# A change to a kernel

A Trainium2 kernel in raw Bass. Each change is traced through the code before it is run; then its result is given, and at the end why.

## The inputs

From the reference program:

~~~python
D_MODEL = 1024
BATCH = 1
SEQ = 256
DEPTH = 2
CTX_LEN = 256
GRID_W = 64
FOURIER_WIDTH = D_MODEL // 4
FOURIER_GROUPS = 4
FOURIER_GROUP_DIM = FOURIER_WIDTH // FOURIER_GROUPS
POOL_WINDOWS = (2, 4, 8, 16)
POOL_WIDTH = D_MODEL // 4
POOL_GROUP_DIM = POOL_WIDTH // len(POOL_WINDOWS)
HEAD_DIM = 64
Q_WIDTH = D_MODEL // 2
N_HEADS = Q_WIDTH // HEAD_DIM
N_KV_HEADS = N_HEADS // 4
GQA_GROUP = N_HEADS // N_KV_HEADS
KV_WIDTH = N_KV_HEADS * HEAD_DIM
ROPE_THETA = 10000.0
ROPE_AX_FREQS = HEAD_DIM // 4
Q_BLOCK = 128
N_BRANCHES = 3
OFF_P = FOURIER_WIDTH
OFF_Q = OFF_P + POOL_WIDTH
OFF_K = OFF_Q + Q_WIDTH
OFF_V = OFF_K + KV_WIDTH
OFF_G = OFF_V + KV_WIDTH
IN_COLS = OFF_G + N_BRANCHES * D_MODEL
PEER_HEADS = 8
PEER_KEYS = 128
PEER_EXPERTS = PEER_KEYS * PEER_KEYS
PEER_TOPK = 16
PEER_KEY_DIM = 128
PEER_QDIM = 2 * PEER_KEY_DIM
PEER_CHUNK = 128
EPS = 1e-6
MIX_WIDTH = 2 * D_MODEL
BLOCK = 128
SWA_HEADS = (MIX_WIDTH // 4) // HEAD_DIM
SWA_WINDOW = 128
def setup_inputs(seed=0):
    out = dict(first_inputs(seed))
    for name, value in second_inputs(seed + 1).items():
        if name != "x":
            out[name + "_2"] = value
    return out
def setup_inputs(seed=0):
    import zlib
    import numpy as np
    out = dict(_drawn_inputs(seed))
    spreads = {}
    factors = {'ctx': 2.732,
     'norm_mix': 4.743,
     'pool_scale': 6.209,
     'q_norm': 8.0,
     'k_norm': 8.0,
     'norm_ffn': 3.415,
     'swa_sinks_2': 8.0,
     'ssm_norm_w_2': 3.658,
     'norm_xq_w_2': 8.0,
     'norm_mem_w_2': 8.0}
    for name, (base, spread) in spreads.items():
        noise = np.random.default_rng([zlib.crc32(name.encode()), seed]).standard_normal(out[name].shape)
        drawn = base * np.exp(spread * noise) if base else spread * noise
        out[name] = jnp.asarray(drawn.astype(out[name].dtype))
    for name, factor in factors.items():
        out[name] = (out[name] * factor).astype(out[name].dtype)
    return out
~~~

## The kernel

This version passes the check below. Parts that the changes do not touch are left out, as marked.

~~~python
from contextlib import ExitStack
from itertools import islice
import numpy as np
import concourse.bass as bass
from concourse import mybir
from concourse.alu_op_type import AluOpType as ALU
ACT = mybir.ActivationFunctionType
F32 = mybir.dt.float32
U32 = mybir.dt.uint32
I32 = mybir.dt.int32
AX = mybir.AxisListType.X
P = 128
DM = 1024
# ... lines 14 to 21 left out
TOPK = 16
PEER_HEADS = 8
PICKS = PEER_HEADS * TOPK
CANDIDATES = 4 * 16 + 12 * 4
EXPERTS = 128 * 128
ROWS = 10
# ... lines 28 to 31 left out
ADA_FIRST, ADA_BLOCKS = 4, 12
# ... lines 33 to 38 left out
        self.sem = nc.alloc_semaphore(name)
# ... lines 40 to 42 left out
    def one(self, by=1):
# ... lines 44 to 78 left out
    first = np.concatenate([tiled(c_len), tiled(s_len), c_ch, s_ch, pools, tiled(c1), tiled(s1)], 1)
# ... lines 80 to 87 left out
def build_kernel(nc, io, out):
# ... lines 89 to 92 left out
    stream = area("stream", 4 * DM).rearrange("p (t d) -> p t d", t=4)
# ... lines 94 to 114 left out
    psum = nc.alloc_psum_tensor("psum", [P, 8, 512], F32)
# ... lines 116 to 120 left out
    step_v, step_a = signal("step_v"), signal("step_a")
# ... lines 122 to 129 left out
    rows_used = signal("rows_used")
    pe_rows = signal("pe_rows")
# ... lines 132 to 141 left out
    def chain(eng, step, ins):
        ins.then_inc(*step.one())
        eng.wait_ge(*step.now())
# ... lines 145 to 152 left out
    def merge_jobs(part):
        jobs = [(cb, br) for cb in range(2) for br in range(3)]
        if part in ("first", "last"):
            return [(cb, br, True, True) for cb, br in jobs if (br == 2) == (part == "last")]
        if part == "kept":
            return [(cb, br, True, False) for cb, br in jobs if br == 2]
        if part == "late":
            return [(cb, br, False, True) for cb, br in jobs if br == 2]
        return [(cb, br, True, part == "all" or br < 2) for cb, br in jobs]
# ... lines 162 to 169 left out
    def plan_merge(l, part):
        for cb, br, gates, branches in merge_jobs(part):
# ... lines 172 to 190 left out
        for b in range(3):
            plan_block(("conv", l, b), w, W2_TOKEN_COLS + 512 * b, W2_TOKEN_COLS + 512 * b + 512)
        plan_block(("dt", l), w, W2_COLS - 16, W2_COLS)
        for b in W2_FIRST + W2_REST + W2_LAST:
            plan_block(("w_in2", l, b), w, 512 * b, min(512 * b + 512, W2_TOKEN_COLS))
        for half in range(2):
            for b in range(2):
                plan_block(("w_out2", l, b, half), io["w_out_2"][l][1024 * half:1024 * half + 1024, :],
                           512 * b, 512 * b + 512)
        plan_memory(l, ("w_mq_2", "w_mo_2"))
    def plan_memory(l, names):
        for name in names:
            for b in range(2):
                plan_block((name, l, b), io[name][l], 512 * b, 512 * b + 512)
    plan_ada()
    for _ in range(2):
        plan_w_in(0)
        if not guest_loads:
            plan_merge(0, "early")
            plan_merge(0, "late")
        else:
            n0 = len(plan)
            plan_merge(0, "first")
            branches_beside(n0, 0)
            plan_merge(0, "last")
        plan_out(0)
        if not guest_loads:
            first_guest = len(plan)
            guest_loads.add(first_guest)
    plan_w_in(1)
    n0 = len(plan)
    plan_merge(1, "first")
    branches_beside(n0, 1)
    plan_merge(1, "kept")
    guest_loads.update(range(first_guest, len(plan)))
    after_gathers = [(len(plan), 2)]
    plan_block(("w_in_kv", 1), io["w_in"][1], 1024, 1280)
    plan_merge(1, "late")
    plan_out(1)
    first_guest = len(plan)
    for l in range(DEPTH):
        plan_memory(l, ("w_mk_2", "w_mv_2"))
    guest_loads.update(range(first_guest, len(plan)))
    after_gathers.append((len(plan), 3))
    plan_second(0)
    plan_second(1)
    used = []
    landing = []
    slot_of = []
    last_user = []
    turn = 0
    in_slot = [None] * (RING + 2)
    for n_load, (_, _, load_parts) in enumerate(plan):
        if n_load in beside_ring:
            slot = beside_ring[n_load][0]
        else:
            turn = (turn + 1) % (2 if n_load in guest_loads else RING)
            slot = turn
        slot_of.append(slot)
        last_user.append(in_slot[slot])
        in_slot[slot] = n_load
        landed[slot].one(16 * len(load_parts))
        landing.append(landed[slot].now())
    memory_kv = nc.dram_tensor("memory_kv", (DEPTH, P, 2, 2048), F32).ap()
    gathers_done = [0]
    issued = [0]
    def gathers_ahead(n):
        return max([count for first, count in after_gathers if n >= first], default=0)
    def slot_view(n):
        key, cols, parts = plan[n]
        k = parts[0][2].shape[1]
        place = beside_ring[n][1] if n in beside_ring else lent if slot_of[n] == 2 else ring[:, slot_of[n] * SLOT:(slot_of[n] + 1) * SLOT]
        return place[:, 0:k * cols].rearrange("p (k n) -> p k n", k=k)
    def issue_loads(sp, small=iter(()), each=4):
        while issued[0] < len(plan):
            n = issued[0]
            before = last_user[n]
            if before is not None and before >= len(used):
                return
            if slot_of[n] == 2 and gathers_ahead(n):
# ... lines 271 to 277 stand in the diff
                sp.wait_ge(*lifted_free[beside_ring[n][2]])
            if before is not None:
                sp.wait_ge(*used[before])
            for p0, np_, src in plan[n][2]:
                sp.dma_start(slot_view(n)[p0:p0 + np_, :, :], src).then_inc(landed[slot_of[n]].sem, 16)
            issued[0] += 1
            for _ in range(each):
                next(small, None)
    def take(pe, key):
        n = len(used)
        assert plan[n][0] == key, (plan[n][0], key)
        pe.wait_ge(*landing[n])
        return slot_view(n)
    def release(signal_=None):
        used.append((signal_ or products).now())
    gather_count = [0]
    host = [None]
    def banks():
        return 6 if host[0] else 8
    def hosted():
        return host[0] and host[0].block
    def run_vector(vector, dve):
        for us in vector(dve) or ():
            us, n = us if isinstance(us, tuple) else (us, None)
            if host[0]:
                host[0].advance(dve, us)
                if n is not None:
                    host[0].mark(n)
    def whole(body):
        def run(eng):
            for _ in body(eng) or ():
                pass
        return run
    def run_stage(tensor=None, vector=None, scalar=None, sync=None):
        if hosted():
            return run_guest(host[0], tensor, vector, scalar, sync)
        if host[0]:
            return run_with_sums(host[0], tensor, vector, scalar, sync)
        with nc.Block(no_gpsimd_drain=True) as block:
            if tensor:
                block.tensor(whole(tensor))
            if vector:
                @block.vector
                def _(dve):
                    run_vector(vector, dve)
            if scalar:
                block.scalar(whole(scalar))
            @block.sync
            def _(sp):
                if sync:
                    sync(sp)
                issue_loads(sp)
    def run_with_sums(work, tensor, vector, scalar, sync):
        work.marks = [(0, work.row)]
        with nc.Block(no_gpsimd_drain=True) as block:
            @block.vector
            def _(dve):
                while work.row < work.target:
                    work.vector_sums(dve)
                if vector:
                    products.watch = work.mark
                    run_vector(vector, dve)
                    products.watch = None
            @block.tensor
            def _(pe):
                work.tensor_sums(pe, max(work.marks[0][1], work.target))
                for n in (tensor(pe) or () if tensor else ()):
                    work.tensor_sums(pe, work.rows_before(n) - (12 if work.row_pe < 8 else 4))
            @block.scalar
            def _(act):
                work.scalar_sums(act, work.target)
                for n in (scalar(act) or () if scalar else ()):
                    work.scalar_sums(act, work.rows_before(n))
                work.scalar_sums(act, work.row)
            @block.gpsimd
            def _(pool):
                work.pool_sums(pool)
            @block.sync
            def _(sp):
                if sync:
# ... lines 358 to 393 left out
    def setup_stage():
# ... lines 395 to 401 left out
        heights = [sum(n for _, n in pack) for pack in packs]
# ... lines 403 to 462 left out
    def load_inputs(sp):
        for t in range(2):
            sp.dma_start(stream[:, t, :], io["x"][0, t * P:t * P + P, :]).then_inc(*loaded.one(16))
            sp.dma_start(stream[:, 2 + t, :], io["ctx"][0, t * P:t * P + P, :]).then_inc(*loaded.one(16))
# ... lines 467 to 501 left out
    def gate_row(which, s):
        return gate_rows[:, (2 * which + s) * DM:(2 * which + s + 1) * DM]
# ... lines 504 to 510 left out
    def make_gain(dve, l, which, ns):
        m, name = ((1, "norm_mix"), (4, "norm_ffn"))[which]
        g = columns[:, where[name][0] + 8 * l:where[name][0] + 8 * l + 8]
        chain(dve, step_v, dve.scalar_tensor_tensor(
            out=gains[which][:, :, 0:ns], in0=mods_v[:, 8 * m:8 * m + 8, 0:ns], scalar=1.0,
# ... lines 516 to 552 left out
    class ModulationSums:
# ... lines 554 to 565 left out
        def firsts(self, row):
            return 8 * sum(n == 2 for n in self.width[:row // 8]) + (row % 8 if row < self.count and self.width[row // 8] == 2 else 0)
# ... lines 568 to 598 left out
        def vector_sums(self, dve):
            i, k = divmod(self.row, 8)
            if self.width[i] == 2:
                if k % 4 == 0:
                    self.await_load(dve, self.row)
                acc, w = self.partial(i, 0), self.weights(self.row)
                if k == 0:
                    self.await_place(dve, i)
                    dve.tensor_scalar(acc, w, cond[:, k, 0:1], None, ALU.mult).then_inc(self.first_steps.sem, 1)
                else:
                    dve.wait_ge(self.first_steps.sem, self.firsts(self.row))
                    dve.scalar_tensor_tensor(out=acc, in0=w, scalar=cond[:, k, 0:1], in1=acc, op0=ALU.mult, op1=ALU.add)\
# ... lines 611 to 626 left out
        def pool_sums(self, pool):
            while self.row_pool <= self.row:
# ... lines 629 to 633 left out
                if k:
# ... lines 635 to 637 left out
                    acc = self.partial(i, self.width[i] - 1)
                    pool.tensor_tensor(out=acc, in0=self.weights(self.row_pool), in1=acc, op=ALU.add)\
# ... lines 640 to 663 left out
    def gates_of(gate_list, row0=0):
# ... lines 665 to 677 left out
        def scalar(act):
            for q in range(len(gate_list) // 4):
                act.wait_ge(*products.at(4 * q + 4))
                w, s, k = gate_list[4 * q]
                act.copy(gate_row(w, s)[:, P * k:P * k + 512], psum[:, q, :]).then_inc(*read_a.one())
# ... lines 683 to 685 left out
    def rest_of_modulation(sums):
        open_stage()
        tensor, gates, scalar = gates_of(gate_entries(0, range(2)))
        def vector(dve):
            dve.wait_ge(sums.summed.sem, ADA_BLOCKS - ADA_FIRST)
# ... lines 691 to 696 left out
    def keep_second_modulation(dve, sums):
        dve.wait_ge(sums.summed.sem, len(sums.blocks))
# ... lines 699 to 702 left out
    def add_rest_of_second(dve, sums, j0, j1, count):
        dve.wait_ge(sums.summed.sem, count)
        raw = psum[:, 7, 0:96].rearrange("p (j s) -> p j s", s=2)
        chain(dve, step_v, dve.tensor_tensor(out=mods_v[:, j0:j1, 0:1], in0=raw[:, j0:j1, 0:1],
                                             in1=ada_bias(1, j0, j1, 1), op=ALU.add))
    def rest_of_second(sums, j0, j1, count):
        open_stage()
        def vector(dve):
            add_rest_of_second(dve, sums, j0, j1, count)
# ... lines 712 to 725 left out
    def first_gain(which, k, s):
        return norm_cols[:, 16 * which + 2 * k + s:16 * which + 2 * k + s + 1]
    def first_shift(which, k, s):
        j = (0 if which == 0 else 3) * 8 + k
        return mods[:, 2 * j + s:2 * j + s + 1]
    def inverse_root(dve, dst, sums, scratch, count):
        w = dst.shape[1]
        v, y, t = (scratch[:, w * i:w * i + w] for i in range(3))
        chain(dve, step_v, dve.tensor_scalar(v, sums, 1.0 / count, NORM_EPS, ALU.mult, ALU.add))
# ... lines 735 to 741 left out
    def norm_stage(tiles, gain, shift, place=None, sync=None):
        open_stage()
        n, nb = len(tiles), banks()
        def scalar(act):
            for i, t in enumerate(tiles):
                act.activation(mixed_v[:, t, :], stream[:, t, :], ACT.Square,
# ... lines 748 to 756 left out
        def vector(dve):
            for i0 in range(0, n, 2):
# ... lines 759 to 762 left out
                for t in tiles[i0:i0 + 2]:
                    dve.tensor_scalar(mixed_v[:, t, :], stream[:, t, :], stats[:, 16 + t:17 + t], None,
# ... lines 765 to 826 left out
    def raw_turn_stage(gain, sync=None):
        open_stage()
        def tensor(pe):
            for g in range(4):
                for q in range(4):
                    k = 4 * (g % 2) + q
                    mm = pe.transpose(psum[:, g, q * P:q * P + P], stream[:, g // 2, k * P:k * P + P], ident)
# ... lines 834 to 842 left out
        def scalar(act):
            for t in range(2):
                act.activation(mixed_v[:, t, :], stream[:, t, :], ACT.Square,
# ... lines 846 to 869 left out
    def linear_stage(jobs, beside=None, sync=None, ahead=None):
# ... lines 871 to 888 left out
        def tensor(pe):
            g = 0
            for job in jobs:
# ... lines 892 to 901 left out
                k_total = sum(w.shape[1] for w in weights)
# ... lines 903 to 932 left out
        def vector(dve):
# ... lines 934 to 938 left out
            for g, (job, it, e) in enumerate(groups):
# ... lines 940 to 945 left out
                if isinstance(dst, tuple):
                    how, gate, c0 = dst
                    x = stream[:, it, c0:c0 + 512]
# ... lines 949 to 1108 left out
    def attention_stage(units, temps, wide, filler=()):
# ... lines 1110 to 1112 left out
        pieces = sum(len(tiles) for _, tiles, _, _ in filler) * KD
# ... lines 1114 to 1131 left out
        def empty(act):
            g = 0
            for key, tiles, _, store in filler:
                for t in tiles:
                    act.wait_ge(*filled.at(g + 1))
                    store(act, t, psum[:, 6 + g % 2, :]).then_inc(*emptied.one())
# ... lines 1138 to 1277 left out
    def merge_stage(l, s, part="all", place=None, beside=None):
# ... lines 1279 to 1281 left out
        jobs = merge_jobs(part)
# ... lines 1283 to 1331 left out
        def vector(dve):
            others = beside(dve) if beside else iter(())
            for q, ((cb, br, gates, branches), t) in enumerate(units):
# ... lines 1335 to 1350 left out
                acc = mixed_v[:, t, 512 * cb:512 * cb + 512]
                dst = acc if br == 0 else tmp
# ... lines 1353 to 1359 left out
                if br:
                    chain(dve, step_v, dve.tensor_tensor(out=acc, in0=acc, in1=tmp, op=ALU.add))
# ... lines 1362 to 1373 left out
    picks_u = area("picks_u", 4 * PICKS, U32).rearrange("p (t j) -> p t j", t=4)
    probs_g = area("probs_g", 4 * PICKS).rearrange("p (t j) -> p t j", t=4)
# ... lines 1376 to 1467 left out
    def sixteen(dve, searches):
        last = [None] * len(searches)
        for part in range(5):
            for i, (values, indices, src) in enumerate(searches):
                if last[i]:
                    dve.wait_ge(*last[i])
                span = slice(0, 8) if part < 3 else slice(8, 16)
                if part in (0, 3):
                    ins = dve.max(values[:, span], src)
                elif part in (1, 4):
# ... lines 1478 to 1484 left out
        both = search_area(t)[:, 0:2 * CANDIDATES].rearrange("p (i n) -> p i n", i=2)
# ... lines 1486 to 1515 left out
        chain(dve, step_v, dve.tensor_tensor(out=first, in0=first, in1=scratch_u, op=ALU.max))
        chain(dve, step_v, dve.tensor_scalar(rough, first, 4.0, None, ALU.mult))
        chain(dve, step_v, dve.scalar_tensor_tensor(out=rough, in0=first, scalar=12.0, in1=rough, op0=ALU.add, op1=ALU.min))
        chain(dve, step_v, dve.scalar_tensor_tensor(out=second, in0=rough, scalar=-4.0, in1=pos, op0=ALU.mult, op1=ALU.add))
# ... lines 1520 to 1537 left out
            dve.wait_ge(*last[i])
            eq4 = hot[i].rearrange("p (h j r) -> p h j r", h=2, r=16)
            keys = best_i[:, 2 * h:2 * h + 4, :].rearrange("p (h s) k -> p h s k", s=2)[:, :, i, :]
            step(i, dve.tensor_tensor(out=eq4, in0=eq4, in1=keys.unsqueeze(2).broadcast_to([P, 2, TOPK, 16]), op=ALU.mult))
        for i in range(2):
            dve.wait_ge(*last[i])
            step(i, dve.tensor_reduce(gathered_i[i][:, cols], hot[i].rearrange("p (j r) -> p j r", r=16), AX, ALU.add))
    def write_picks(dve, l, t):
        chain(dve, step_v, dve.scalar_tensor_tensor(out=side_f, in0=gathered_i[0], scalar=128.0, in1=gathered_i[1],
                                                    op0=ALU.mult, op1=ALU.add))
        if l:
            chain(dve, step_v, dve.tensor_scalar(side_f, side_f, float(l * EXPERTS), None, ALU.add))
        dve.tensor_copy(picks_u[:, t, :], side_f).then_inc(*picked.one())
    def last_picks(l, t, after):
        open_stage()
        def vector(dve):
            pair_indices(dve, t, PEER_HEADS - 2)
            dve.wait_ge(*step_v.now())
            write_picks(dve, l, t)
            after(dve)
        run_stage(vector=vector)
    def probabilities(t):
        open_stage()
        vector, scalar = softmax_work(t)
        run_stage(vector=vector, scalar=scalar)
    def softmax_work(t):
        def vector(dve):
            tv = top.rearrange("p (h k) -> p h k", k=TOPK)
            chain(dve, step_v, dve.tensor_reduce(spare[:, 0:8], tv, AX, ALU.max))
            dve.tensor_tensor(out=tv, in0=tv, in1=spare[:, 0:8].unsqueeze(2).broadcast_to([P, 8, TOPK]),
                              op=ALU.subtract).then_inc(*ready_v.one())
            yield 3.6
            dve.wait_ge(*ready_a.at(1))
            gv = probs_g[:, t, :].rearrange("p (h k) -> p h k", k=TOPK)
            chain(dve, step_v, dve.tensor_reduce(spare[:, 8:16], gv, AX, ALU.add))
            chain(dve, step_v, dve.reciprocal(spare[:, 16:24], spare[:, 8:16]))
            chain(dve, step_v, dve.tensor_tensor(out=gv, in0=gv, in1=spare[:, 16:24].unsqueeze(2).broadcast_to([P, 8, TOPK]),
                                                 op=ALU.mult))
        def scalar(act):
            yield None
            act.wait_ge(*ready_v.at(1))
            act.activation(probs_g[:, t, :], top, ACT.Exp).then_inc(*ready_a.one())
        return vector, scalar
    def topk_stage(l, t):
        open_stage()
        hot = search_area(t)
        softmax, scalar = softmax_work(t)
        def step(dve, ins):
            chain(dve, step_v, ins)
        def vector(dve):
            if t % 2:
                if stored.total:
                    dve.wait_ge(*stored.now())
                for i, _ in enumerate(search_work(dve, t)):
                    yield 2.6 if i % 3 == 2 else 2.2
                dve.wait_ge(*step_v.now())
            step(dve, dve.tensor_copy(best_i, best_u))
            yield 1.5
            places(dve, pos_u, side_u, side_f, second_f)
            for side in range(2):
                yield 3.6
                eq = hot.rearrange("p (j r) -> p j r", r=16)
                step(dve, dve.tensor_tensor(out=eq, in0=(side_f, second_f)[side].unsqueeze(2).broadcast_to([P, PICKS, 16]),
                                            in1=iota16.unsqueeze(1).broadcast_to([P, PICKS, 16]), op=ALU.is_equal))
                eq4 = hot.rearrange("p (h j r) -> p h j r", h=PEER_HEADS, r=16)
                keys = best_i.rearrange("p (h s) k -> p h s k", s=2)[:, :, side, :]
                step(dve, dve.tensor_tensor(out=eq4, in0=eq4, in1=keys.unsqueeze(2).broadcast_to([P, PEER_HEADS, TOPK, 16]),
                                            op=ALU.mult))
                yield 3.6
                step(dve, dve.tensor_reduce(gathered_i[side], eq, AX, ALU.add))
            write_picks(dve, l, t)
            yield from softmax(dve)
        run_stage(vector=vector, scalar=scalar)
    dots = area("dots", PICKS)
    EARLY, LATE = PICKS - 16, 16
    BEHIND = 3
    WEIGH = 8
    kept_row = psum[:, 6:8, :].rearrange("p a b -> p (a b)")
    tables_dram = [io[n].rearrange("l n d -> (l n) d") for n in ("peer_u", "peer_v")]
    diags = [heads[:, P * i:P * i + P] for i in range(DIAGS)]
# ... lines 1618 to 1625 stand in the diff
            self.first = rows_used.total
            self.count = 4 * PICKS
            self.row = self.row_pe = self.row_act = 0
            self.owed = 0.0
            self.scratch = scratch
            self.row_us = None
            self.limit = self.count
            self.marks = []
        def place(self, row):
            ph, j = divmod(row, PICKS)
            return 2 * self.s + ph // 2, ph % 2, j, self.first + row
        def mark(self, n):
            self.marks.append((n, self.row))
        def rows_before(self, n):
            if n is None:
                return self.row
            return min([max(row for m, row in self.marks if m <= n)] + [row for m, row in self.marks if m >= n])
        def advance(self, dve, us):
            self.owed += us
            while self.row < self.limit and self.owed >= self.row_us[self.row // PICKS % 2]:
                self.owed -= self.row_us[self.row // PICKS % 2]
                self.vector_row(dve)
        def reach(self, row):
            @self.block.vector
            def _(dve):
                while self.row < row:
                    self.vector_row(dve)
            @self.block.tensor
            def _(pe):
                self.tensor_rows(pe, row)
            @self.block.scalar
            def _(act):
                self.scalar_rows(act, row)
        def host(self, stage, row_us, limit=4 * PICKS):
            self.row_us, self.limit, self.owed = row_us, limit, 0.0
            stage()
        def keep(self, dve, t):
            dve.tensor_copy(kept_row, mixed_v[:, t, :]).then_inc(*kept.one())
            dve.wait_ge(*kept.now())
        def vector_row(self, dve):
            t, which, j, r = self.place(self.row)
            if which == 0 and j == 0 and self.row:
                self.keep(dve, t)
            if which == 0 and j == EARLY:
                dve.wait_ge(rows_used.sem, r)
                self.ask(dve, t, 0, EARLY)
            if which == 0 and j == EARLY + WEIGH:
                self.weigh(dve, t, 0, EARLY, 2 * (r // (2 * PICKS)) + 1)
            if which == 1 and j == 0:
                dve.wait_ge(rows_used.sem, r)
            if which == 1 and j == LATE - WEIGH:
                self.ask(dve, t, EARLY, PICKS)
            if which == 1 and j == LATE:
                self.weigh(dve, t, EARLY, PICKS, 2 * (r // (2 * PICKS)) + 2)
            dve.wait_ge(gathered[r % ROWS].sem, 16 * (r // ROWS + 1))
            src, weight = row_slot(r), dots[:, j:j + 1]
            if which == 0:
# ... lines 1683 to 1698 stand in the diff
            while self.row_act < stop:
                t, which, j, r = self.place(self.row_act)
                self.row_act += 1
                if which == 0 and j == EARLY:
# ... lines 1703 to 1709 stand in the diff
                    act.wait_ge(rows_used.sem, r)
                if j == EARLY:
                    act.wait_ge(rows_used.sem, r - EARLY + LATE + 1)
                if n >= DIAGS:
                    act.wait_ge(pe_rows.sem, n - DIAGS + 1)
                act.activation(diags[n % DIAGS], ident, ACT.Copy, scale=dots[:, j:j + 1]).then_inc(diag_ready.sem, 1)
        def tensor_rows(self, pe, stop, behind=0):
            stop = max(stop - behind, stop // (2 * PICKS) * 2 * PICKS)
# ... lines 1718 to 1724 stand in the diff
                    pe.wait_ge(rows_used.sem, r)
                pe.wait_ge(gathered[r % ROWS].sem, 16 * (r // ROWS + 1))
                pe.wait_ge(diag_ready.sem, n + 1)
                pe.matmul(kept_row[:, 0:512], diags[n % DIAGS], row_slot(r)[:, 0:512],
                          start=j == 0, stop=j == PICKS - 1).then_inc(pe_rows.sem, 1)
        def ask(self, dve, t, c0, c1):
            cube, arg = (v[:, c0:c1] for v in self.scratch[0:2])
            dots_ = dots[:, c0:c1]
            c = -2.0 * float(np.sqrt(2.0 / np.pi))
            chain(dve, step_v, dve.tensor_tensor(out=cube, in0=dots_, in1=dots_, op=ALU.mult))
            chain(dve, step_v, dve.tensor_scalar(cube, cube, 0.044715 * c, c, ALU.mult, ALU.add))
            chain(dve, step_v, dve.tensor_tensor(out=arg, in0=cube, in1=dots_, op=ALU.mult))
            dve.tensor_scalar(arg, arg, 80.0, -80.0, ALU.min, ALU.max).then_inc(*asked.one())
        def answer(self, act, c0, c1, nth):
            arg, power = (v[:, c0:c1] for v in self.scratch[1:3])
            act.wait_ge(asked.sem, nth)
            act.activation(power, arg, ACT.Exp).then_inc(*answered.one())
        def weigh(self, dve, t, c0, c1, nth):
            power, low, part = (v[:, c0:c1] for v in self.scratch[2:5])
            dots_, probs = dots[:, c0:c1], probs_g[:, t, c0:c1]
            chain(dve, step_v, dve.tensor_tensor(out=part, in0=dots_, in1=probs, op=ALU.mult))
            dve.wait_ge(answered.sem, nth)
            chain(dve, step_v, dve.tensor_scalar(low, power, 1.0, None, ALU.add))
            chain(dve, step_v, dve.reciprocal(low, low))
            chain(dve, step_v, dve.tensor_tensor(out=dots_, in0=low, in1=part, op=ALU.mult))
        def store(self, dve, t):
            chain(dve, step_v, dve.tensor_tensor(out=kept_row, in0=kept_row, in1=gate_row(1, t // 2), op=ALU.mult))
            chain(dve, step_v, dve.tensor_tensor(out=stream[:, t, :], in0=kept_row, in1=stream[:, t, :], op=ALU.add))
    begun = [0]
    def experts_stage(s, gelu_row, guests, sync=None, follows=None):
        first, picked0 = rows_used.total, 2 * gather_count[0]
        gather_count[0] += 1
        def gather(pool, row, tile0, first, picked0):
            r, back = first + row, first + row - ROWS
            t, which, j = tile0 + row // (2 * PICKS), row // PICKS % 2, row % PICKS
            if which == 0 and j == 0:
# ... lines 1761 to 1767 stand in the diff
            pool.indirect_dma_start(
                out=row_slot(r), out_offset=None, in_=tables_dram[which],
                in_offset=bass.IndirectOffsetOnAxis(ap=picks_u[:, t, j:j + 1], axis=0),
            ).then_inc(gathered[r % ROWS].sem, 16)
        def gpsimd(pool):
            for row in range(begun[0], 4 * PICKS):
                gather(pool, row, 2 * s, first, picked0)
            if follows is not None:
                for row in range(until_kept):
                    gather(pool, row, 2 * follows, first + 4 * PICKS, picked0 + 2)
        until_kept = (ROWS - 1 - first - 4 * PICKS) % ROWS if follows is not None else 0
        with nc.Block(no_gpsimd_drain=follows is not None) as block:
            work = RowWork(block, s, [gelu_row[:, PICKS * i:PICKS * i + PICKS] for i in range(6)])
            block.gpsimd(gpsimd)
            if sync:
                block.sync(sync)
            @block.vector
            def _(dve):
                work.keep(dve, 2 * s)
            host[0] = work
            for guest in guests:
                if isinstance(guest, int):
                    work.reach(guest)
                else:
                    work.host(*guest)
            host[0] = None
            work.reach(work.count)
            @block.sync
            def _(sp):
                issue_loads(sp)
                if stored.total:
                    sp.wait_ge(*stored.now())
        rows_used.total += PICKS * 4
        gathers_done[0] += 1
        begun[0] = until_kept
    def turn_heads(s, tiles):
        q_t, k_t = heads[:, 2048:3072].rearrange("p (c t) -> p c t", c=4), heads[:, 3072:3584]
        groups = []
        for t in tiles:
            j = t - 2 * s
            src = rotated(t) if j < 2 else mixed_v[:, t, 0:640]
            if j < 2:
                groups.append(([src[:, c * P:c * P + P] for c in range(4)],
                               [(0, 512, q_t[:, :, j * P:j * P + P], HD ** -0.5)]))
            groups.append(([src[:, 512:640]], [(0, 128, k_t[:, j * P:j * P + P], 1.0)]))
        turn_stage(groups)
    def first_attention(s):
        q_t, k_t = heads[:, 2048:3072].rearrange("p (c t) -> p c t", c=4), heads[:, 3072:3584]
        tiles = (2 * s, 2 * s + 1)
        key_tiles = [0, 1, 2, 3] if s == 0 else [2, 3]
        def values(k, half):
            if k < 2:
                return proj1[:, k, 1152 + 64 * half:1216 + 64 * half]
            return context_kv[:, k - 2, 128 + 64 * half:192 + 64 * half]
        units = []
        for t in tiles:
            for half in range(2):
                for c in range(4):
                    rows = slice(64 * half, 64 * half + 64)
                    span = slice((t % 2) * P, (t % 2) * P + P)
                    units.append(dict(
                        keys=P * len(key_tiles), scores=[(q_t[rows, c, span], k_t[rows, 0:P * len(key_tiles)])],
                        outputs=[dict(values=lambda k, half=half: values(k, half), p0=64 * half, np=64, c0=0, w=128,
                                      turned=True, dst=attn_t[s][rows, c, span])]))
        wide = P * len(key_tiles)
        attention_stage(units, sims_area[:, 0:7 * wide], wide)
    cos1 = tables[:, 3328:3456].rearrange("p (t d) -> p t d", t=2)
    sin1 = tables[:, 3456:3584].rearrange("p (t d) -> p t d", t=2)
    def attention_base(s):
        def base(t):
            if s == 0 and t >= 2:
                return context_kv[:, t - 2, 0:128]
            return proj1[:, t % 2, 512:1152]
        return base
    def input_norm(l, tiles, place=None, sync=None):
        norm_stage(tiles, lambda k, t: first_gain(0, k, t // 2), lambda k, t: first_shift(0, k, t // 2), place, sync)
    def project(l, s, with_context, place, sync=None):
        tiles = [2 * s, 2 * s + 1]
        def lhs(k, t):
            return normed(k, t) if place is None else turned_s[place][:, k, (t % 2) * P:(t % 2) * P + P]
        def store(t, b):
            if s == 0 and t >= 2:
                return context_kv[:, t - 2, :]
            return proj1[:, t % 2, 512 * b:min(512 * b + 512, 1280)]
        linear_stage([([("w_in", l, b)], "rows", tiles + [2, 3] if b == 2 and with_context else tiles, lhs,
                       lambda t, b=b: store(t, b)) for b in range(3)], sync=sync)
# ... lines 1854 to 1873 left out
    def to_keys(l, s):
        tiles = [2 * s, 2 * s + 1]
        return [lambda: turn_mixed(s, HALVED),
                lambda: linear_stage([([("w_out", l, b)], "rows", tiles, normed, ("add", lambda t: gate_row(0, s), 512 * b))
# ... lines 1878 to 1880 left out
    def first_block():
        places = ([(1024 * (i % 4), i - 4) for i in range(8)] + [(2048 + 1024 * (i % 2), i - 2) for i in range(8, 12)]
                  + [(2048 + 512 * i, 10) for i in range(2)])
        sums = ModulationSums("head_sums", [(0, b) for b in range(ADA_FIRST, ADA_BLOCKS)] + [(1, b) for b in range(6)], places)
        ada_stage(load_beside)
        project_, branch, merge, turn, attend, merge_late = mix_latents(0, await_small)
        host[0] = sums
        sums.host(lambda: input_norm(0, [0, 1, 2, 3], None, more_of_small))
        sums.host(project_, 3.0)
        sums.host(branch)
        sums.host(merge, 2.75)
        sums.host(turn)
        sums.host(attend, 6.5)
        sums.host(merge_late, 2.4)
        sums.host(lambda: rest_of_modulation(sums), None, ROWS_OF_FIRST)
        turn, out_, norm, back, keys = to_keys(0, 0)
        sums.host(turn)
        sums.host(out_, 2.5)
        sums.host(norm)
        sums.host(back)
        sums.host(keys, 2.0)
        sums.host(lambda: last_picks(0, 0, after=lambda dve: keep_second_modulation(dve, sums)), None, sums.count)
        host[0] = None
        def beside(stages, row_us, limit=4 * PICKS):
            return [(stage, row_us, limit) for stage in stages]
        wide, slim = (1.2, 0.45), (0.4, 0.4)
        search = lambda l, t: beside([lambda: topk_stage(l, t)], slim, 2 * PICKS)
        experts_stage(0, gate_row(0, 0), beside([lambda: probabilities(0), lambda: expert_gates(range(2))] + mix_context_first(0), wide) + [PICKS] + search(0, 1)
# ... lines 1909 to 1911 left out
        experts_stage(1, gate_row(0, 1), beside([second_modulation] + early[:4], wide) + [PICKS] + search(0, 3)
                      + beside(early[4:], wide))
        sums = ModulationSums("middle_sums", [(1, b) for b in range(6, ADA_BLOCKS)],
                              [(c0, i - 4) for i, c0 in enumerate((1024, 1536, 3072, 3584, 1024, 1536))])
        host[0] = sums
        for stage, pace in zip(mix_late(1), (None, 2.6, None, None, 4.8, 2.0)):
            sums.host(stage, pace)
        turn, out_, norm, back, keys = to_keys(1, 0)
        sums.host(turn)
        sums.host(out_, 1.8)
        sums.host(lambda: rest_of_second(sums, 24, 40, 4), None, 32)
        sums.host(norm)
        sums.host(back)
        sums.host(keys, 3.4)
        sums.host(lambda: last_picks(1, 0, after=lambda dve: add_rest_of_second(dve, sums, 40, 48, 6)), None, sums.count)
        host[0] = None
        memory = [lambda l=l: memory_stages(l) for l in range(DEPTH)]
        experts_stage(0, gate_row(0, 1), beside([lambda: probabilities(0), await_memory, lambda: expert_gates(range(1)), memory[0]], wide) + [PICKS] + search(1, 1)
# ... lines 1930 to 1951 left out
    def load_second(sp):
        sp.dma_start(tables[:, 0:2304], io["second"]).then_inc(*loaded.one(16))
        for t in range(2):
            sp.dma_start(stream[:, 2 + t, :], io["mem_2"][0, t * P:t * P + P, :]).then_inc(*loaded.one(16))
# ... lines 1956 to 1974 left out
    def small_work(l):
        z = soft[:, 176:224].rearrange("p (t h) -> p t h", t=2)
        e, r, s, acc = (soft[:, 224 + 48 * i:272 + 48 * i].rearrange("p (t h) -> p t h", t=2) for i in range(4))
# ... lines 1978 to 1983 left out
        def vector(dve, banks, products_before):
# ... lines 1985 to 1998 left out
            step(dve.tensor_scalar(acc, s, 1.0 / 19, None, ALU.mult))
            for odd in (17, 15, 13, 11, 9, 7, 5, 3):
                step(dve.scalar_tensor_tensor(out=acc, in0=acc, scalar=1.0 / odd, in1=s, op0=ALU.add, op1=ALU.mult))
            step(dve.scalar_tensor_tensor(out=acc, in0=acc, scalar=1.0, in1=r, op0=ALU.add, op1=ALU.mult))
            step(dve.tensor_scalar(acc, acc, 2.0, None, ALU.mult))
            step(dve.scalar_tensor_tensor(out=softened, in0=z, scalar=0.0, in1=acc, op0=ALU.max, op1=ALU.add))
# ... lines 2005 to 2059 left out
    def second_attention(l):
# ... lines 2061 to 2094 left out
        def store(b):
            def to_gates(act, t, src):
                cols = min(512, W2_TOKEN_COLS - 512 * b)
                return act.activation(proj2[:, t, 512 * b:512 * b + cols], src[:, 0:cols], ACT.Copy, scale=roots[:, t:t + 1])
            return to_gates
        attention_stage(units, turned[:, 2048:3840], 256, [(("w_in2", l, b), range(2), normed, store(b)) for b in W2_LAST])
    x_rows = turned[:, 0:2048].rearrange("p (t d) -> p t d", t=2)
    x_dt = turned[:, 2048:4096].rearrange("p (t d) -> p t d", t=2)
    def ssm_stage(l, y_t):
# ... lines 2104 to 2182 left out
        def add_half(dve, b):
            for t in range(2):
                dve.wait_ge(*filled.at(5 + 2 * b + t))
                x = stream[:, t, 512 * b:512 * b + 512]
# ... lines 2187 to 2311 left out
    def final_stage():
# ... lines 2313 to 2321 left out
        def scalar(act):
            for t in range(2):
                act.activation(mixed_v[:, t, :], stream[:, t, :], ACT.Square,
                               accum_out=stats[:, t:t + 1]).then_inc(*ready_a.one())
        def vector(dve):
# ... lines 2327 to 2329 left out
            for t in range(2):
                dve.scalar_tensor_tensor(out=mixed_v[:, t, :], in0=stream[:, t, :], scalar=stats[:, 16 + t:17 + t],
# ... lines 2332 to 2361 left out
~~~

## The check

Each version is built for the chip and then run in the instruction-level simulator with its race detector on. The run must end, and the outputs must be finite and agree with the reference within bounds. A version can fail by a data race, a semaphore race, a deadlock, NaN or inf, wrong values, a read of memory that it has not written, or a refusal by the build. The simulator fills memory that was never written with NaN and refuses most reads of bytes that still belong to an earlier tile.

## Change 1, to the kernel above

~~~diff
--- before.py
+++ after.py
@@ -271,7 +271,7 @@
                 if gathers_done[0] < gathers_ahead(n):
                     return
                 sp.wait_ge(rows_used.sem, gathers_ahead(n) * 4 * PICKS)
-                sp.wait_ge(pe_rows.sem, gathers_ahead(n) * 2 * PICKS)
+                sp.wait_ge(pe_rows.sem, v_index(gathers_ahead(n) * 4 * PICKS))
             if n in beside_ring and beside_ring[n][3]:
                 if beside_ring[n][2] not in lifted_free:
                     return
@@ -1618,8 +1618,11 @@
     def row_slot(r):
         u = r % ROWS
         return row_slots[u] if u < 9 else mixed_v[:, 2 * (r // (4 * PICKS) % 2), :]
+    SPLIT = (True, True, True, False, True, False)
+    other_row = psum[:, 4:6, :].rearrange("p a b -> p (a b)")
     def v_index(r):
-        return r // (2 * PICKS) * PICKS + max(0, r % (2 * PICKS) - PICKS)
+        t = r // (2 * PICKS)
+        return PICKS * sum(SPLIT[:t]) + (max(0, r % (2 * PICKS) - PICKS) if t < len(SPLIT) and SPLIT[t] else 0)
     class RowWork:
         def __init__(self, block, s, scratch):
             self.block, self.s = block, s
@@ -1683,16 +1686,22 @@
                 dve.scalar_tensor_tensor(out=src, in0=src, scalar=1.0, in1=kept_row, op0=ALU.mult, op1=ALU.mult,
                                          accum_out=weight).then_inc(rows_used.sem, 1)
             else:
-                acc, part = kept_row[:, 512:1024], src[:, 512:1024]
-                if j == 0:
+                if SPLIT[t]:
+                    acc, part, sums = kept_row[:, 512:1024], src[:, 512:1024], 1
+                else:
+                    acc, part, sums = (kept_row, other_row)[j % 2], src, 2
+                if j < sums:
                     dve.tensor_scalar(acc, part, weight, None, ALU.mult).then_inc(rows_used.sem, 1)
                 else:
-                    dve.wait_ge(rows_used.sem, r)
+                    dve.wait_ge(rows_used.sem, r + 1 - sums)
                     dve.scalar_tensor_tensor(out=acc, in0=part, scalar=weight, in1=acc, op0=ALU.mult, op1=ALU.add)\
                        .then_inc(rows_used.sem, 1)
                 if j == PICKS - 1:
                     dve.wait_ge(rows_used.sem, r + 1)
-                    dve.wait_ge(pe_rows.sem, v_index(r + 1))
+                    if SPLIT[t]:
+                        dve.wait_ge(pe_rows.sem, v_index(r + 1))
+                    else:
+                        chain(dve, step_v, dve.tensor_tensor(out=kept_row, in0=kept_row, in1=other_row, op=ALU.add))
                     self.store(dve, t)
             self.row += 1
         def scalar_rows(self, act, stop):
@@ -1703,7 +1712,7 @@
                     self.answer(act, 0, EARLY, 2 * (r // (2 * PICKS)) + 1)
                 if which == 1 and j == LATE - WEIGH:
                     self.answer(act, EARLY, PICKS, 2 * (r // (2 * PICKS)) + 2)
-                if which == 0:
+                if which == 0 or not SPLIT[t]:
                     continue
                 n = v_index(r)
                 if j == 0:
@@ -1718,7 +1727,7 @@
             while self.row_pe < stop:
                 t, which, j, r = self.place(self.row_pe)
                 self.row_pe += 1
-                if which == 0:
+                if which == 0 or not SPLIT[t]:
                     continue
                 n = v_index(r)
                 if j == 0:
@@ -1761,7 +1770,7 @@
                 pool.wait_ge(picked.sem, picked0 + t % 2 + 1)
             if back >= 0:
                 pool.wait_ge(rows_used.sem, back + 1)
-                if back // PICKS % 2:
+                if back // PICKS % 2 and SPLIT[back // (2 * PICKS)]:
                     pool.wait_ge(pe_rows.sem, v_index(back) + 1)
             if row < ROWS and r % ROWS == ROWS - 1:
                 pool.wait_ge(kept.sem, picked0 + 1)
~~~

### Trace

1. The hunks, in order.
 - 274: the `sp` wait on `pe_rows` goes from `gathers_ahead(n) * 2 * PICKS` to `v_index(gathers_ahead(n) * 4 * PICKS)`.
 - 1618: adds `SPLIT` (six flags) and `other_row` (PSUM banks 4 and 5), and makes `v_index` count only split tiles.
 - 1683: in vector rows an unsplit tile keeps two sums, `kept_row` (banks 6, 7) and `other_row`, each 1024 wide, added at the end. A split tile keeps DVE on columns 512 to 1023.
 - 1703 and 1718: ACT and PE skip rows when `not SPLIT[t]`.
 - 1761: the gather waits on `pe_rows` only if `SPLIT[back // (2 * PICKS)]`.

2. `v_index` by hand. PICKS = 128, so a tile is 256 rows and a stage 512. The printed calls are `experts_stage(0, ...)`, `experts_stage(1, ...)`, `experts_stage(0, ...)`, so `rows_used.total` starts at 0, 512 and 1024. Global tiles are 0,1 / 2,3 / 4,5, matching the six flags.
 - Tiles 0 to 2: value rows give 0..127, 128..255, 256..383.
 - Tile 3 (False): constant 384.
 - Tile 4: 384..511.
 - Tile 5 (False): constant 512.
 - `v_index(1536)`: t = 6, sum of all flags 4, so 512.

3. Hunk 274. With `gathers_ahead` = 2 the wait is `v_index(1024)` = 384, which is three split tiles of 128 matmuls, correct if tile 3 issues none. `v_index` is a name in the enclosing function; the branch passes only once `gathers_done[0]` reaches 2, which is after RowWork exists. With 3 the wait is 512. Whether 512 covers all matmuls depends on tile 5, taken up in step 5.

4. Which t indexes `SPLIT` inside RowWork? `place` returns `2 * self.s + ph // 2, ph % 2, j, self.first + row`. That t is the stream tile, 0..3, while `v_index` and `gather` use `r // (2 * PICKS)`, the global tile.
 - Stage 1: t = 0,1 and global 0,1. Flags agree.
 - Stage 2: t = 2,3 and global 2,3. Flags agree: True, False.
 - Stage 3, s = 0: t = 0,1 while global is 4,5. Tile 4: `SPLIT[0]` True against `SPLIT[4]` True, agree. Tile 5: `SPLIT[1]` True against `SPLIT[5]` False, disagree.

5. Tile 5 is followed from r = 1408 (row 384 of stage 3, which = 1, j = 0).
 - ACT: `if which == 0 or not SPLIT[t]` with t = 1 does not skip. n = `v_index(1408)` = 512. The wait `pe_rows >= 512 - DIAGS + 1` can be met by tile 4's matmuls alone. It writes `diags[512 % DIAGS]` and raises `diag_ready` to 513.
 - PE: does not skip either; waits `diag_ready >= 513` and reads the same `diags[512 % DIAGS]`.
 - j = 1 (r = 1409): n is again 512. ACT's waits hold the same values as before, already satisfied. It writes the same slot while PE's j = 0 matmul may be reading it. PE's j = 1 waits again for 513, already met, so it need not see ACT's second write.
 - Middle, j = 64: the same slot and the same values.
 - j = 112 (EARLY): ACT waits `rows_used >= r - 112 + 17`, which concerns DVE, not PE.
 So nothing orders about 127 ACT writes to one SBUF block against the PE reads. The Trainium skill's overview states that engines run in parallel and synchronise only through semaphores; no semaphore here separates these.

6. Is the store of tile 5 ordered? At j = 127, r + 1 = 1536: `SPLIT[1]` is True, so `dve.wait_ge(pe_rows.sem, v_index(r + 1))` waits for 512, the count at the end of tile 4. PE raises `pe_rows` to 640 through tile 5. `self.store` then reads and overwrites all of `kept_row`, including bank 6, with PE possibly still accumulating there. A second unordered pair, this one in PSUM.

7. Gather in tile 5. For row 394, back = 1408, `back // PICKS % 2` = 1, but `SPLIT[5]` is False, so only `rows_used >= 1409` is waited. DVE used only columns 512..1023; PE reads `row_slot(r)[:, 0:512]`. The slot can be overwritten by the gather under the matmul. A third unordered pair.

8. Could tile 5 hang instead? Every wait there has a lower threshold than a full count: 512 on `pe_rows`, 513 on `diag_ready`. Tile 4 gives 512 of each, and ACT gives the 513th `diag_ready` with no dependence on PE's tile 5. All are met, so no cycle. `pe_rows` is raised by PE alone and `diag_ready` by ACT alone on the printed lines, so these are not multi-source waits.

9. Tile 3, the path really unsplit. j = 0 writes `kept_row` after `rows_used >= r` from the dot rows. j = 1 writes `other_row` first. j = 2 waits `r + 1 - 2`, meaning row r - 2 is done: same accumulator, ordered. j = 127 waits r + 1 before the add, so both sums are complete. ACT and PE skip; `v_index` stays 384; tile 4 continues at 384 with no gap. That chain closes.

10. `other_row` is banks 4 and 5, while `banks()` still returns `6 if host[0] else 8`, so guests may use banks 0 to 5. Stage 2 runs `beside(early[4:], wide)` with limit 512 after `search(0, 3)`, so the limit alone would let a guest reach tile 3's value rows from row 384. If such a guest writes banks 4 or 5, it clashes with the running sum. The contents of `early` and the bank choice per stage are left out, so this stays possible only.

11. The added `tensor_tensor(out=kept_row, in0=kept_row, in1=other_row)` has both inputs in PSUM. The Trainium skill's PSUM page states that VectorE may take at most one tensor input from PSUM, and that the second is read as zeros with no error reported. That would drop the odd picks of tile 3. Whether the builder refuses it is not visible here.

12. Ranking. The index mismatch of step 4 leaves tile 5 with unordered ACT/PE, PE/DVE and DMA/PE accesses on the printed lines, whatever the schedule of guests. The bank clash of step 10 would also be a data race. The two-PSUM add is a rival, as a refusal or as wrong values, but depends on unseen builder behaviour. The forecast is a data race, most firmly on `diags[512 % DIAGS]` in the third experts stage.

Verdict before the run: it fails with a data race (chance of passing: 4 in 100).

### Result

The version was refused by the build.

~~~text
AssertionError: tensor_tensor: in0 and in1 cannot both be in PSUM; an instruction reads at most one non-scalar input from PSUM (copy one to SBUF first)
  line 1803, in experts_stage: work.reach(work.count)
  line 1652, in reach: @self.block.vector
  line 1655, in _: self.vector_row(dve)
  line 1704, in vector_row: chain(dve, step_v, dve.tensor_tensor(out=kept_row, in0=kept_row, in1=other_row, op=ALU.add))
~~~

## Trying a fix

Step 11 found it: the message's `in0` and `in1` are `kept_row` and `other_row`, added at line 1704, reached from line 1803. For this add, one of the two sums must leave PSUM; in `mixed_v[:, t, :]` it also avoids step 10's banks. Step 4's index slip is mended at all four lookups.

~~~diff
--- before.py
+++ after.py
@@ -1620,5 +1620,4 @@
         return row_slots[u] if u < 9 else mixed_v[:, 2 * (r // (4 * PICKS) % 2), :]
     SPLIT = (True, True, True, False, True, False)
-    other_row = psum[:, 4:6, :].rearrange("p a b -> p (a b)")
     def v_index(r):
         t = r // (2 * PICKS)
@@ -1687,8 +1686,8 @@
                                          accum_out=weight).then_inc(rows_used.sem, 1)
             else:
-                if SPLIT[t]:
+                if SPLIT[r // (2 * PICKS)]:
                     acc, part, sums = kept_row[:, 512:1024], src[:, 512:1024], 1
                 else:
-                    acc, part, sums = (kept_row, other_row)[j % 2], src, 2
+                    acc, part, sums = (kept_row, mixed_v[:, t, :])[j % 2], src, 2
                 if j < sums:
                     dve.tensor_scalar(acc, part, weight, None, ALU.mult).then_inc(rows_used.sem, 1)
@@ -1699,8 +1698,8 @@
                 if j == PICKS - 1:
                     dve.wait_ge(rows_used.sem, r + 1)
-                    if SPLIT[t]:
+                    if SPLIT[r // (2 * PICKS)]:
                         dve.wait_ge(pe_rows.sem, v_index(r + 1))
                     else:
-                        chain(dve, step_v, dve.tensor_tensor(out=kept_row, in0=kept_row, in1=other_row, op=ALU.add))
+                        chain(dve, step_v, dve.tensor_tensor(out=kept_row, in0=kept_row, in1=mixed_v[:, t, :], op=ALU.add))
                     self.store(dve, t)
             self.row += 1
@@ -1713,5 +1712,5 @@
                 if which == 1 and j == LATE - WEIGH:
                     self.answer(act, EARLY, PICKS, 2 * (r // (2 * PICKS)) + 2)
-                if which == 0 or not SPLIT[t]:
+                if which == 0 or not SPLIT[r // (2 * PICKS)]:
                     continue
                 n = v_index(r)
@@ -1728,5 +1727,5 @@
                 t, which, j, r = self.place(self.row_pe)
                 self.row_pe += 1
-                if which == 0 or not SPLIT[t]:
+                if which == 0 or not SPLIT[r // (2 * PICKS)]:
                     continue
                 n = v_index(r)
~~~

The add now reads one PSUM and one SBUF tensor, and all engines choose by the global tile. Both unsplit tiles are a stage's second, so `mixed_v[:, t, :]` is free once `keep` has copied it, and slot 9 lies in the first tile's row. The new risk is a left-out guest stage that uses that row late in stage 2 or 3; guests likely stay on the other tiles. A pass is likely. Chance of passing: 77 in 100.

The patched version passed the check.

The run confirms that the patched version builds and passes the check; it was not run on a chip. The patch cures the fault: the second sum moves to SBUF, and the DVE-only tiles stay. It gives up only `other_row` in PSUM. That `mixed_v[:, t, :]` "is free" guesses at left-out guest lines; the pass bears it out. No run tested the four index edits alone, so their need rests on the code.

## Why change 1 failed

The deciding rule is the Trainium skill's PSUM page limit of one tensor input from PSUM for a VectorE instruction. Before the change each value tile had a single DVE sum, in `kept_row`, and every instruction on it took its other tensor from SBUF: `part`, `gate_row` or `stream`. The second PSUM sum made the final add the first instruction here to pair two PSUM tensors.

On a chip. The build refuses this version, so no program exists and nothing reaches a chip.

The trace in hindsight. Step 11 found the exact instruction and rule, then set it aside: "Whether the builder refuses it is not visible here." Step 12 ranked it below the race as depending on "unseen builder behaviour". So step 12's forecast of a data race did not come true: the add of tile 3, in the second printed stage, is refused while the kernel is built. That comes before any simulated access, so also before the tile 5 races of steps 5 to 7.

The index mismatch of step 4 is real in the code, though its races were never run. The patched version lacks it: `SPLIT[r // (2 * PICKS)]` replaces `SPLIT[t]` in vector, scalar and tensor rows. Step 10's bank clash stayed only possible; the patched version no longer uses `other_row`, so the pass does not settle it.

To carry over. When a change adds a VectorE instruction with two tensor inputs, or moves an input into PSUM, check the memory of both: at most one may lie in PSUM; pointer scalars do not count, nor do the inputs of the `MATCH_VALUE_LOAD` + `FIND_INDEX_8` and `MATCH_VALUE_LOAD` + `MATCH_REPLACE_8` pairs. A broken operand rule that the build checks is met before any race, which only a run can show.
